# A change to a kernel

A Trainium2 kernel in raw Bass. Each change is traced through the code before it is run; then its result is given, and at the end why.

## The inputs

From the reference program:

~~~python
D_MODEL = 1024
BATCH = 1
SEQ = 2048
DEPTH = 1
DEC_BATCH = 8
DEC_SEQ = 1
PAST_LEN = 16384
PAGE_SIZE = 128
ML_HEADS = 4
ML_DK = D_MODEL // 8
ML_DV = D_MODEL // 8
ML_WIDTH = ML_HEADS * ML_DV
ML_QK_WIDTH = ML_HEADS * ML_DK
ML_CHUNK = 128
CM_HEADS = 4
CM_HEAD_DIM = D_MODEL // 8
CM_WIDTH = CM_HEADS * CM_HEAD_DIM
CM_CHUNK = 128
MIX_WIDTH = ML_WIDTH + CM_WIDTH
IN_SIZES = (ML_QK_WIDTH, ML_QK_WIDTH, ML_WIDTH, ML_WIDTH, ML_HEADS, ML_HEADS, CM_WIDTH, CM_WIDTH)
N_IN = sum(IN_SIZES)
D_FF = -(-8 * D_MODEL // (3 * 256)) * 256
N_MOD = 6
EPS = 1e-6
kernel_name = "hybrid_mlstm_chunkmlp_decode_step"
_drawn_inputs = setup_inputs
def setup_inputs(seed: int = 0) -> dict:
    key = jax.random.key(seed)
    ks = jax.random.split(key, 24)
    f = jnp.float32
    nrm = lambda k_, s: jax.random.normal(k_, s, f)
    inp = {}
    inp['x_prompt'] = nrm(ks[0], (BATCH, SEQ, D_MODEL))
    inp['x_sample'] = nrm(ks[1], (DEC_BATCH, DEC_SEQ, D_MODEL))
    inp['c_prompt'] = nrm(ks[2], (BATCH, D_MODEL))
    inp['c_sample'] = nrm(ks[3], (DEC_BATCH, D_MODEL))
    inp['state_mlstm_C'] = 0.5 * nrm(ks[4], (DEPTH, DEC_BATCH, ML_HEADS, ML_DV, ML_DK))
    inp['state_mlstm_n'] = 0.5 * nrm(ks[5], (DEPTH, DEC_BATCH, ML_HEADS, ML_DK))
    inp['state_mlstm_m'] = nrm(ks[6], (DEPTH, DEC_BATCH, ML_HEADS))
    inp['w_ada'] = nrm(ks[7], (DEPTH, D_MODEL, N_MOD * D_MODEL)) * D_MODEL ** -0.5
    inp['b_ada'] = 0.02 * nrm(ks[8], (DEPTH, N_MOD * D_MODEL))
    inp['g_norm1'] = 1.0 + 0.05 * nrm(ks[9], (DEPTH, D_MODEL))
    inp['w_in'] = nrm(ks[10], (DEPTH, D_MODEL, N_IN)) * D_MODEL ** -0.5
    f_bias = jnp.broadcast_to(jnp.linspace(3.0, 6.0, ML_HEADS, dtype=f), (DEPTH, ML_HEADS))
    i_bias = 0.1 * nrm(ks[11], (DEPTH, ML_HEADS))
    inp['b_gate'] = jnp.concatenate([i_bias, f_bias + 0.05 * nrm(ks[12], (DEPTH, ML_HEADS))], axis=-1)
    inp['g_mlstm_head'] = 1.0 + 0.05 * nrm(ks[13], (DEPTH, ML_HEADS, ML_DV))
    inp['ln_v_g'] = 1.0 + 0.05 * nrm(ks[14], (DEPTH, CM_HEADS, CM_HEAD_DIM))
    inp['ln_v_b'] = 0.02 * nrm(ks[15], (DEPTH, CM_HEADS, CM_HEAD_DIM))
    inp['w_s'] = nrm(ks[16], (DEPTH, CM_HEADS, CM_CHUNK, CM_CHUNK)) * CM_CHUNK ** -0.5
    inp['b_s'] = 1.0 + 0.1 * nrm(ks[17], (DEPTH, CM_HEADS, CM_CHUNK))
    inp['w_out'] = nrm(ks[18], (DEPTH, MIX_WIDTH, D_MODEL)) * MIX_WIDTH ** -0.5
    inp['g_norm2'] = 1.0 + 0.05 * nrm(ks[19], (DEPTH, D_MODEL))
    inp['w_gate_up'] = nrm(ks[20], (DEPTH, D_MODEL, 2 * D_FF)) * D_MODEL ** -0.5
    inp['w_down'] = nrm(ks[21], (DEPTH, D_FF, D_MODEL)) * D_FF ** -0.5
    inp['g_final'] = 1.0 + 0.05 * nrm(ks[22], (D_MODEL,))
    return inp
def setup_inputs(seed=0):
    import zlib
    import numpy as np
    out = dict(_drawn_inputs(seed))
    spreads = {}
    factors = {'g_mlstm_head': 4.37, 'ln_v_b': 2.856}
    for name, (base, spread) in spreads.items():
        noise = np.random.default_rng([zlib.crc32(name.encode()), seed]).standard_normal(out[name].shape)
        drawn = base * np.exp(spread * noise) if base else spread * noise
        out[name] = __import__('jax').numpy.asarray(drawn.astype(out[name].dtype))
    for name, factor in factors.items():
        out[name] = (out[name] * factor).astype(out[name].dtype)
    return out
~~~

## The kernel

This version passes the check below. Parts that the changes do not touch are left out, as marked.

~~~python
from contextlib import ExitStack
import concourse.bass as bass
from concourse import mybir
F32 = mybir.dt.float32
F32R = mybir.dt.float32r
BF16 = mybir.dt.bfloat16
ALU = mybir.AluOpType
ACT = mybir.ActivationFunctionType
AX = mybir.AxisListType
P = 128
D = 1024
KT = D // P
SEQ = 2048
BLK = 512
NBLK = SEQ // BLK
TT = BLK // P
H = 4
HW = H * P
NB = 8
R = NB + 1
NMOD = 6
DFF = 2816
FT = DFF // P
N_IN = 6 * HW + 2 * H
Q0, K0, V0, O0, GATE0 = 0, HW, 2 * HW, 3 * HW, 4 * HW
U0 = GATE0 + 2 * H
S0 = U0 + HW
EPS = 1e-6
QSCALE = float(P) ** -0.5
MASKED = -1.0e30
IN_COLS = [c0 + P * i for c0 in (V0, K0, Q0, S0, O0, U0) for i in range(H)]
N_WIN = len(IN_COLS)
N_OUT = KT
S_OUT = N_WIN
S_UP = S_OUT + N_OUT
S_DOWN = S_UP + 2 * FT
DOWN_K = [(0, 6), (6, 11), (11, 17), (17, 22)]
ND = len(DOWN_K)
# ... lines 39 to 45 left out
    def __init__(self, sem, per=0, before=0):
        self.sem, self.per, self.before = sem, per, before
    def at(self, blk, n):
        return blk * self.per + (self.before + n)
def hybrid_step(nc, x_prompt, x_sample, c_prompt, c_sample, state_C, state_n, state_m, w_ada, b_ada,
# ... lines 51 to 54 left out
    with ctx:
        base = 16512
        def place(name, shape, dt, at):
            return nc.alloc_sbuf_tensor_at(name, shape, dt, offset=base + at)
# ... lines 59 to 66 left out
        hT_hi, HT = new("hT_hi", [P, KT, BLK], F32R)
        hT_lo, _ = new("hT_lo", [P, KT, BLK], F32R)
        act_hi, U = new("act_hi", [P, FT, BLK], F32R)
        act_lo, _ = new("act_lo", [P, FT, BLK], F32R)
        x_sb, X = new("x_sb", [P, TT, D], F32)
        x1, X1 = new("x1", [P, TT, D], F32)
        work, WK = new("work", [P, 4, BLK], F32)
        raw, _ = new("raw", [P, 2, KT, P], F32)
        w_hi, WH = new("w_hi", [P, 2, KT, P], F32R)
        w_lo, WL = new("w_lo", [P, 2, KT, P], F32R)
        kb = 1024
# ... lines 78 to 86 left out
        rows = place("rows", [P, 8, BLK], F32, U + 32 * kb)
# ... lines 88 to 96 left out
        CT, _ = new("CT", [P, H, P], F32)
        NT, _ = new("NT", [P, H], F32)
# ... lines 99 to 109 left out
        ident, _ = new("ident", [P, P], F32)
# ... lines 111 to 121 left out
        dg, DG = new("dg", [P, TT, P], F32)
        junk = place("junk", [P, D], BF16, DG)
        ssum, _ = new("ssum", [P, 2, TT], F32)
        ssall, _ = new("ssall", [P, TT], F32)
        msq, _ = new("msq", [P, TT], F32)
        rrt, _ = new("rrt", [P, TT], F32)
        WD, _ = new("WD", [P, TT, H], F32)
        dd, _ = new("dd", [P, 4, H], F32)
        SS, _ = new("SS", [P, TT, H], F32)
# ... lines 131 to 133 left out
        MV, _ = new("MV", [P, TT, H, 2], F32)
# ... lines 135 to 153 left out
        s_y = beside("s_y", [D])
        assert s_off[0] <= TT * D * 4
        stage = place("stage", [P, 4, KT * 512], F32, U)
# ... lines 157 to 165 stand in the diff
        lnrow = place("lnrow", [NB, 2, HW], F32, X1 + 12 * kb)
        xs = place("xs", [R, D], F32, WK)
        tmp = place("tmp", [P, D], F32, WK + 4 * kb)
# ... lines 169 to 172 left out
        n0 = place("n0", [NB, H, P], F32, WL)
        bcx = place("bcx", [NB, 4, H, NB], F32, WL + 2 * kb)
        colq = place("colq", [P, 16, H, NB], F32, WL + 3 * kb)
        sm = {}
        sm_at = [WL + 5 * kb]
        for n, w in (("g", 8), ("bg", 8), ("nA", 4), ("e", 4), ("l", 4), ("lf", 4), ("mi", 4), ("m", 4),
                     ("m0", 4), ("em", 4), ("qk", 4), ("nq", 4), ("den", 4), ("den2", 4), ("quant", 16),
                     ("sums", 1), ("mean2", 1), ("r", 1), ("w00", 4), ("bs0", 4), ("mean", 4), ("var", 4),
# ... lines 181 to 187 stand in the diff
        T = bank[2:4]
        SP_, EP_, N1, N2 = bank[4:8]
        VST_BANK = [T[0], T[1], N1, N2]
        ML_BANK = [T[0], T[1], SP_, EP_]
# ... lines 192 to 194 left out
        def sem(name):
            if name not in sems:
                sems[name] = ctx.enter_context(nc.semaphore(name))
            return sems[name]
        def signal(name, per, before=0):
            return Signal(sem(name), per, before)
        raw_in = [signal(f"raw_in{i}", 16 * NSLAB // 2) for i in range(2)]
        hi_done = signal("hi_done", NSLAB)
# ... lines 203 to 208 stand in the diff
        ztr = signal("ztr", 2 * KT, 2)
        zadd = signal("zadd", 2 * KT, 2)
        x_in = signal("x_in", 16)
        x_next = signal("x_next", 1)
        squared = signal("squared", 4 * TT, TT)
        ms = signal("ms", 3, 1)
        rs = signal("rs", 3, 1)
        dg_done = signal("dg_done", 2, 1)
# ... lines 217 to 260 left out
        def each_head(ap, n=P):
            return ap.unsqueeze(2).broadcast_to([ap.shape[0], ap.shape[1], n])
# ... lines 263 to 267 left out
        N_ADA = NMOD * D // 512
# ... lines 269 to 271 left out
        thin_used = signal("thin_used", 0, 4)
# ... lines 273 to 276 left out
        def _(sp):
# ... lines 278 to 298 left out
            with sp.Fori(0, NBLK) as blk:
# ... lines 300 to 306 left out
                with sp.Fori(0, FT) as i:
                    for u in range(2):
                        sp.wait_ge(lo_done.sem, lo_done.at(blk, S_UP + u - 1) + i * 2)
                        sp.dma_start(raw[:, u, :, :], up_v[:, :, bass.ds(i * P + u * DFF, P)])\
                            .then_inc(raw_in[u].sem, 16)
                with sp.Fori(0, KT) as i:
                    for q, (k0, k1) in enumerate(DOWN_K):
                        sp.wait_ge(lo_done.sem, lo_done.at(blk, S_DOWN + q - 1) + i * ND)
# ... lines 315 to 321 left out
        def _(pool):
            pool.memset(half[:, :], -0.5).then_inc(sem("half_set"), 1)
            pool.memset(ident[:, :], 0.0).then_inc(sem("z_ident"), 1)
# ... lines 325 to 329 left out
            for m in (ident, identb):
                pool.affine_select(out=m[:, :], in_=m[:, :], compare_op=ALU.not_equal, fill=1.0, base=0,
                                   pattern=[[-1, P]], channel_multiplier=1).then_inc(sem("consts"), 1)
            pool.affine_select(out=mask[:, :], in_=mask[:, :], compare_op=ALU.is_ge, fill=MASKED, base=0,
                               pattern=[[1, P]], channel_multiplier=-1).then_inc(sem("consts"), 1)
            pool.affine_select(out=last_row[:, :], in_=last_row[:, :], compare_op=ALU.not_equal, fill=1.0,
                               base=-(P - 1), pattern=[[0, P]], channel_multiplier=1)\
                .then_inc(sem("consts"), 1)
            pool.affine_select(out=sel[:, :, :], in_=sel[:, :, :], compare_op=ALU.not_equal, fill=1.0,
                               base=0, pattern=[[-1, H], [0, P]], channel_multiplier=1)\
                .then_inc(sem("consts"), 1)
            pool.wait_ge(sem("ws_in"), 16)
            pool.affine_select(out=w_raw[:, :, :], in_=w_raw[:, :, :], compare_op=ALU.is_ge, fill=0.0,
                               base=0, pattern=[[0, H], [-1, P]], channel_multiplier=1)\
# ... lines 344 to 364 stand in the diff
                        pool.wait_ge(col_done.sem, col_done.at(blk, 1))
# ... lines 366 to 371 left out
                for src_done, src, root_done, roots, x, done in (
# ... lines 373 to 375 left out
                    power(root_done.sem, by_row(roots), by_row(src), TT * H, P)
                    pool.wait_ge(root_done.sem, root_done.at(blk, 1))
                    v = x[:, :, :, :].rearrange("p c h e -> p (c h) e")
                    pool.tensor_tensor(v, v, each_head(by_row(roots)), ALU.mult).then_inc(done.sem, 1)
# ... lines 380 to 382 left out
                if not last:
                    pool.wait_ge(zadd.sem, zadd.at(blk, KT))
                    pool.dma_start(x_sb[:, :, :], x_v[bass.ds(blk + 1, 1)].rearrange("o p i d -> p (o i) d"))\
                        .then_inc(x_in.sem, 16)
                    pool.wait_ge(x_in.sem, x_in.at(blk, 32))
                    pool.sem_inc(x_next.sem, 1)
# ... lines 389 to 396 left out
                if not last:
                    pool.sem_inc(x1_free.sem, 1)
# ... lines 399 to 405 stand in the diff
            pool_block(NBLK - 1, True)
            pool.dma_start(m_prompt[0].rearrange("o h -> h o"), mst[0:H, 0:1]).then_inc(sem("fin_out"), 16)
            pool.wait_ge(sem("fin_set"), 1)
            pool.dma_start(C_prompt[0, 0].rearrange("h e d -> e h d"),
                           work[:, 0].rearrange("p (h d) -> p h d", h=H)).then_inc(sem("fin_out"), 16)
            pool.dma_start(n_prompt[0, 0], work[0:H, 1, 0:P]).then_inc(sem("fin_out"), 16)
            pool.wait_ge(sem("fin_out"), 48)
        @block.scalar
        def _(act):
            def fetch(name, dst, src, single=False):
                act.dma_start(dst, src, allow_slow_non_contiguous=single).then_inc(sem(name), 16)
            act.wait_ge(sem("c_in"), 16)
            act.wait_ge(sem("cp_in"), 16)
            act.activation(xs[:, :], xs[:, :], ACT.Silu).then_inc(sem("c_silu"), 1)
# ... lines 420 to 436 left out
            fetch("srow_in", lnrow[:, 0, :], ln_g.rearrange("o h e -> o (h e)").broadcast_to([NB, HW]))
            fetch("srow_in", lnrow[:, 1, :], ln_b.rearrange("o h e -> o (h e)").broadcast_to([NB, HW]))
            fetch("srow_in", sm["bg"][:, :], b_gate.broadcast_to([NB, 2 * H]))
            fetch("srow_in", sm["m0"][:, :], state_m[0])
# ... lines 441 to 448 stand in the diff
                act.activation(tmp[0:NB, :], xs[0:NB, :], ACT.Square, accum_out=sm["sums"][:, :])\
# ... lines 450 to 455 stand in the diff
            act.activation(sm["l"][:, :], sm["e"][:, :], ACT.Ln, bias=1.0).then_inc(sem("ls"), 1)
            act.wait_ge(sem("wargs"), 1)
            act.activation(sm["quant"][:, 4:12], sm["quant"][:, 4:12], ACT.Exp).then_inc(sem("wexp"), 1)
            act.activation(sm["em"][:, :], sm["m"][:, :], ACT.Exp, scale=-1.0).then_inc(sem("wexp"), 1)
            fetch("thin_out", m_sample[0], sm["m"][:, :])
            act.activation(proj[:, U0:U0 + 2 * HW], proj[:, U0:U0 + 2 * HW], ACT.Gelu_apprx_tanh)\
                .then_inc(sem("gelus"), 1)
            act.wait_ge(sem("oTs"), 1)
# ... lines 464 to 469 stand in the diff
            fetch("thin_out", vs_sample[0].rearrange("b s h e -> (b s) (h e)"), proj[:, S0:S0 + HW])
            act.wait_ge(sem("thin_out"), 64)
            def split_hi(blk, s, used=True, j=0):
                act.wait_ge(raw_in[s % 2].sem, raw_in[s % 2].at(blk, 16 * (s // 2 + 1)) + j * 8)
# ... lines 474 to 488 stand in the diff
                act.activation(work[:, 2 + k % 2], NT_BANK[k % 4][:, :], ACT.Identity,
                               scale=a_col[:, k:k + 1], bias=b_col[:, k:k + 1]).then_inc(h32.sem, 1)
            def mix_slab(blk, s):
                h = s % H
                dst, f, scale = [(vT, ACT.Copy, 1.0), (kT, ACT.Copy, 1.0), (qT, ACT.Copy, QSCALE),
# ... lines 494 to 496 left out
                act.activation(dst[:, h, :], G[s % 2][:, :], f, scale=scale).then_inc(evac.sem, 1)
            def gate_log(blk):
                act.wait_ge(row_n.sem, row_n.at(blk, 1))
                act.activation(rows[0:H, 3, :], rows[0:H, 2, :], ACT.Exp).then_inc(row_e.sem, 1)
                act.wait_ge(row_e.sem, row_e.at(blk, 1))
                act.activation(rows[0:H, 4, :], rows[0:H, 3, :], ACT.Ln, bias=1.0).then_inc(row_l.sem, 1)
# ... lines 503 to 512 left out
            def chunk_a(blk, c):
# ... lines 514 to 516 left out
                act.activation(k_tm[:, :, :], T[0][:, :], ACT.Copy).then_inc(ktm_done.sem, 1)
# ... lines 518 to 524 left out
            def act_block(blk, last):
                for step in PRE + MIX:
# ... lines 527 to 530 left out
                    elif step == "GV":
                        act.wait_ge(evac.sem, evac.at(blk, 4 * H))
                        act.activation(vsT[:, :, :], vsT[:, :, :], ACT.Gelu_apprx_tanh)\
                            .then_inc(gv_done.sem, 1)
                    elif step == "SO":
                        act.wait_ge(evac.sem, evac.at(blk, 5 * H))
                        act.activation(sigT[:, :, :], sigT[:, :, :], ACT.Sigmoid).then_inc(so_done.sem, 1)
# ... lines 538 to 541 left out
                    elif step[:-1] == "V":
                        c = int(step[1])
                        act.wait_ge(vtr.sem, vtr.at(blk, c + 1))
                        act.activation(v_tm[:, c], T[c % 2][:, :], ACT.Copy).then_inc(vtm_done.sem, 1)
# ... lines 546 to 558 left out
                squares(blk, 0, x1, D - 2 * P, D, 1)
                for k in range(KT):
                    norm_tile(blk, 0, k, A2, modT[:, 3 * KT:4 * KT])
                with act.Fori(0, FT) as i:
# ... lines 563 to 569 stand in the diff
                        .then_inc(act_hi_done.sem, 1)
# ... lines 571 to 586 stand in the diff
                    split_four(1, i * (2 * ND))
                    out_gate(blk, i, 1, S_DOWN + 2 * ND, 2 * ND, KT, modT, 5 * KT)
                    split_four(2, i * (2 * ND))
                    out_gate(blk, i, 2, S_DOWN + 3 * ND, 2 * ND, KT, modT, 5 * KT)
# ... lines 591 to 596 left out
                squares(blk, 1 if last else 2, x1)
            def out_gate(blk, i, u, done, step, first, gates, g0):
                act.wait_ge(slab_used.sem, slab_used.at(blk, done) + i * step)
                act.wait_ge(ztr.sem, ztr.at(blk, first + u - 1) + i * 2)
                act.activation(work[:, u % 2], G[u % 2][:, :], ACT.Copy,
# ... lines 602 to 609 stand in the diff
                act_block(blk, False)
            act_block(NBLK - 1, True)
            act.wait_ge(sem("s_done"), 1)
            fetch("ys_out", y_sample.rearrange("b s d -> (b s) d"), s_y[0:NB, :])
            act.wait_ge(sem("ys_out"), 16)
        @block.vector
        def _(ve):
# ... lines 617 to 619 left out
            def link(ins):
                at["n"] += 1
                ins.then_inc(chain.sem, 1)
                if at["blk"] is None:
                    ve.wait_ge(chain.sem, at["n"])
                else:
                    ve.wait_ge(chain.sem, chain.at(at["blk"], at["n"]))
            def round_off(n):
                while at["n"] < n:
                    k = min(n - at["n"], 100)
                    ve.sem_inc(chain.sem, k)
# ... lines 631 to 640 left out
            link(ve.memset(mst[:, :], 0.0))
            ve.wait_ge(sem("consts"), 5)
# ... lines 643 to 648 stand in the diff
                    ve.wait_ge(thin_used.sem, thin_used.at(0, u + 1) + i * 2)
                    m = mod[:, bass.ds(i * 1024 + u * 512, 512)]
                    ve.tensor_tensor(m, G[u][0:R, :], m, ALU.add).then_inc(thin_ev.sem, 1)
# ... lines 652 to 660 left out
            ve.tensor_copy(cmb_rh[0:1, :, :], N2[0:1, :]).then_inc(sem("rsum_set"), 1)
# ... lines 662 to 675 left out
            def sample_norm(sums, mean, root, gain):
                ve.wait_ge(sem(sums), 1)
                ve.tensor_scalar(sm["mean2"][:, :], sm["sums"][:, :], 1.0 / D, EPS, ALU.mult, ALU.add)\
                    .then_inc(sem(mean), 1)
                ve.wait_ge(sem(root), 1)
# ... lines 681 to 696 left out
            for j, (c, n) in enumerate(thin_in_cols):
                ve.wait_ge(thin_used.sem, thin_used.at(0, TH_IN + j + 1))
                link(ve.tensor_copy(proj[:, c:c + n], G[(TH_IN + j) % 2][0:NB, 0:n]))
                ve.sem_inc(thin_ev.sem, 1)
            q8, k8, v8 = (proj[:, c:c + HW] for c in (Q0, K0, V0))
# ... lines 702 to 708 stand in the diff
            ve.wait_ge(sem("ls"), 1)
            link(ve.scalar_tensor_tensor(out=sm["lf"][:, :], in0=g[:, H:2 * H], scalar=0.0,
                                         in1=sm["l"][:, :], op0=ALU.min, op1=ALU.subtract))
            link(ve.tensor_tensor(sm["mi"][:, :], sm["lf"][:, :], sm["m0"][:, :], ALU.add))
            link(ve.tensor_tensor(sm["m"][:, :], sm["mi"][:, :], g[:, 0:H], ALU.max))
            ve.tensor_tensor(wi8, sm["mi"][:, :], sm["m"][:, :], ALU.subtract)
            ve.tensor_tensor(wg8, g[:, 0:H], sm["m"][:, :], ALU.subtract).then_inc(sem("wargs"), 1)
# ... lines 716 to 723 left out
            link(ve.scalar_tensor_tensor(out=sm["den"][:, :], in0=sm["nq"][:, :], scalar=QSCALE, in1=wi8,
                                         op0=ALU.mult, op1=ALU.mult))
            link(ve.tensor_tensor(sm["den2"][:, :], sm["den"][:, :], s8, ALU.add))
            link(ve.scalar_tensor_tensor(out=sm["den"][:, :], in0=sm["den2"][:, :], scalar=-1.0,
                                         in1=sm["den2"][:, :], op0=ALU.mult, op1=ALU.max))
# ... lines 729 to 740 left out
            ve.wait_ge(sem("bc_ps"), 1)
            ve.tensor_copy(colq[:, 12:16, :, :].rearrange("p a h b -> p (a h b)"), EP_[:, 0:4 * H * NB])
# ... lines 743 to 762 stand in the diff
            link(ve.scalar_tensor_tensor(out=colq[:, 5], in0=colq[:, 2], scalar=QSCALE, in1=wiT,
                                         op0=ALU.mult, op1=ALU.mult))
            link(ve.tensor_tensor(colq[:, 6], colq[:, 4], colq[:, 5], ALU.add))
            link(ve.tensor_tensor(colq[:, 11], colq[:, 6], rdT, ALU.mult))
            ve.tensor_tensor(colq[:, 7], colq[:, 11], colq[:, 11], ALU.mult).then_inc(sem("sqml"), 1)
# ... lines 768 to 783 stand in the diff
            for h in range(H):
# ... lines 785 to 800 stand in the diff
            ve.wait_ge(sem("thin_out"), 64)
            def split_lo(blk, s, j=0):
                ve.wait_ge(hi_done.sem, hi_done.at(blk, s + 1) + j)
                ve.tensor_tensor(w_lo[:, s % 2], raw[:, s % 2], w_hi[:, s % 2].bitcast(F32),
                                 ALU.subtract).then_inc(lo_done.sem, 1)
# ... lines 806 to 823 stand in the diff
                    split_vector(hT_hi[:, k, :], hT_lo[:, k, :], work[:, 2 + k % 2])\
                        .then_inc(h_ready.sem, 1)
# ... lines 826 to 835 left out
            def gate_scans(blk, between):
# ... lines 837 to 847 left out
                for c in range(TT):
                    t = slice(c * P, (c + 1) * P)
                    last = (c + 1) * P - 1
# ... lines 851 to 860 left out
            def decays(blk):
                ve.wait_ge(wd_ps.sem, wd_ps.at(blk, 1))
                link(ve.tensor_copy(WD[:, :, :].rearrange("p c h -> p (c h)"), T[1][:, 0:TT * H]))
                ve.sem_inc(wd_done.sem, 1)
# ... lines 865 to 895 left out
            def vs_stats(blk, between):
# ... lines 897 to 908 left out
                mean = MV[:, :, :, 0].rearrange("p c h -> p (c h)")
# ... lines 910 to 919 left out
            def gate_u(blk, h):
                ve.wait_ge(evac.sem, evac.at(blk, 5 * H + h + 1))
# ... lines 922 to 957 left out
                add(blk, first + 6, src, 0, 6 * P)
                add(blk, first + 7, src, 1, 7 * P)
            handlers = {"R1": gate_sum, "COL": gate_columns, "WD": decays, "CMS": spatial}
# ... lines 961 to 967 stand in the diff
                raw_ps = s_ps[:, 0, 0:n, :, :]
                link(ve.tensor_copy(raw_ps, ps[:, 0:n * 2 * NB].rearrange("p (k v b) -> p k v b", v=2, b=NB)))
                link(ve.tensor_tensor(out, raw_ps[:, :, 0, :], raw_ps[:, :, 1, :], ALU.add))
# ... lines 971 to 990 left out
            def sample_up():
                halves(SP_, FT, s_g[:, :, :])
                halves(EP_, FT, s_u[:, :, :])
                ve.sem_inc(sem("s_up"), 1)
# ... lines 995 to 997 left out
            def ve_block(blk, last):
# ... lines 999 to 1023 left out
                diagonals(blk, 0)
                norm_tiles(blk, 0, range(KT))
# ... lines 1026 to 1035 stand in the diff
                                     act_hi[:, bass.ds(i, 1), :].bitcast(F32), ALU.subtract)\
                        .then_inc(act_ready.sem, 1)
                if not last:
                    diagonals(blk, 1)
                ve.wait_ge(slab_used.sem, slab_used.at(blk, S_DOWN))
# ... lines 1041 to 1064 left out
            ve.tensor_copy(work[0:H, 1, 0:P], T[1][0:H, 0:P]).then_inc(sem("fin_set"), 1)
# ... lines 1066 to 1070 left out
        def _(pe):
            mm = pe.matmul
            pe.sem_inc(thin_used.sem, 4)
            pe.wait_ge(sem("consts"), 5)
# ... lines 1075 to 1092 left out
            pe.transpose(T[1][:, 0:NPR], prm[:, :], ident[0:NPR, 0:NPR]).then_inc(sem("prm_ps"), 1)
# ... lines 1094 to 1106 left out
            pe.wait_ge(thin_ev.sem, thin_ev.at(0, N_ADA))
# ... lines 1108 to 1126 left out
            pe.wait_ge(sem("proj_set"), 1)
# ... lines 1128 to 1135 left out
            pe.wait_ge(sem("oTs"), 1)
            pe.wait_ge(sem("sel8_set"), 1)
            for b in range(NB):
                if b >= 2:
                    pe.wait_ge(sem("C_upd"), b - 1)
# ... lines 1141 to 1154 stand in the diff
            pe.sem_inc(ztr.sem, 2)
            def product(out, slot, rhs_hi, rhs_lo, tiles, start=True, stop=True, before_tile=None):
                for n, (k, r) in enumerate(tiles):
                    if before_tile is not None:
                        before_tile(k)
                    last = n == len(tiles) - 1
# ... lines 1161 to 1179 left out
            def norm_out(blk, n, x_tiles, ks):
                pe.wait_ge(dg_done.sem, dg_done.at(blk, n + 1))
# ... lines 1182 to 1281 left out
            def mix_slab(blk, s):
                slab_ready(blk, s)
                pe.wait_ge(evac.sem, evac.at(blk, max(s - 1, 0)))
                product(G[s % 2][:, :], s % 2, hT_hi, hT_lo, every).then_inc(slab_used.sem, 1)
            def to_tokens(blk, ev, u, n_ev, j=0):
                pe.wait_ge(evac.sem, evac.at(blk, n_ev) + j)
# ... lines 1288 to 1305 left out
                to_tokens(blk, first + 7, 1, e0 + 8)
            pe.sem_inc(zadd.sem, 2)
# ... lines 1308 to 1313 stand in the diff
            norm_out(0, -1, x_sb, range(KT))
            def pe_block(blk, last):
# ... lines 1316 to 1329 left out
                def out_gemm(n, u, i):
                    slab_ready(blk, S_OUT + n, i * 2)
                    pe.wait_ge(evac.sem, evac.at(blk, S_OUT + n - 1) + i * 2)
# ... lines 1333 to 1346 left out
                with pe.Fori(0, FT // 2) as half_i:
                    for pair in range(2):
# ... lines 1349 to 1354 stand in the diff
                            pe.wait_ge(sem("s_h_set"), 1)
                            ins = sample_product(s_columns(SP_, pair, n), 0, s_h, every)
                        ins.then_inc(slab_used.sem, 1)
                        slab_ready(blk, S_UP + 2 * pair + 1, slabs)
                        pe.wait_ge(gated.sem, gated.at(blk, pair) + n)
# ... lines 1360 to 1363 left out
                def down_gemm(n, u, i):
                    pe.wait_ge(evac.sem, evac.at(blk, N_WIN + N_OUT + FT + n - 1) + i * 2)
# ... lines 1366 to 1390 left out
            pe.transpose(T[1][0:H, 0:P], NT[:, :], ident[:, :]).then_inc(sem("fin_ps"), 1)
# ... lines 1392 to 1418 left out
~~~

## The check

Each version is built for the chip and then run in the instruction-level simulator with its race detector on. The run must end, and the outputs must be finite and agree with the reference within bounds. A version can fail by a data race, a semaphore race, a deadlock, NaN or inf, wrong values, a read of memory that it has not written, or a refusal by the build. The simulator fills memory that was never written with NaN and refuses most reads of bytes that still belong to an earlier tile. The race detector takes semaphore waits and drains, with what follows from them, as order. Queue order serves between TensorE's matmuls and transposes, except in the row-tile case below; on another engine it does not order a compute instruction's write after an earlier compute instruction's read, whatever the distance. It also counts as data races, when nothing orders them, two engines on one PSUM bank and 32-partition quadrant, reads included; two matmuls from different row tiles of one tiling mode into one bank and quadrant; and two Pool instructions in which different Q7 cores both read or both write the same 16 partitions, the cores being counted from each operand's start partition. A wait on an engine's compute instruction covers its earlier compute instructions. Most reads of SBUF or PSUM bytes last written under another tensor's name are refused, padding included.

## Change 1, to the kernel above

~~~diff
--- before.py
+++ after.py
@@ -157,9 +157,9 @@
         proj = place("proj", [NB, N_IN], F32, U + 64 * kb)
         mod = place("mod", [R, NMOD * D], F32, HT)
         hTs = place("hTs", [P, KT, R], F32, HT + 24 * kb)
-        mixTs = place("mixTs", [P, 2 * H, NB], F32, HT + 26 * kb)
+        mixTs = place("mixTs", [P, 2 * H, NB], F32, WL + 7 * kb)
         prm = place("prm", [NPR, P], F32, HT + 27 * kb)
-        C0 = place("C0", [P, NB, H, P], F32, X)
+        C0 = place("C0", [P, NB, H, P], F32, U + 48 * kb)
         hrow = place("hrow", [NB, D], F32, X1)
         g1b = place("g1b", [NB, D], F32, X1 + 4 * kb)
         sel8 = place("sel8", [NB, NB, P], F32, X1 + 8 * kb)
@@ -181,7 +181,7 @@
                      ("rv", 4)):
             sm[n] = place("sm_" + n, [NB, w], F32, sm_at[0])
             sm_at[0] += 32 if w <= 8 else 64
-        assert sm_at[0] <= WL + 8 * kb
+        assert sm_at[0] <= WL + 7 * kb
         assert base + top[0] <= 229344, top[0]
         bank = [ctx.enter_context(nc.psum_tensor(f"bank{i}", [P, 512], F32)) for i in range(8)]
         G = bank[0:2]
@@ -203,6 +203,7 @@
         lo_done = signal("lo_done", NSLAB)
         slab_used = signal("slab_used", NSLAB, 1)
         evac = signal("evac", N_WIN + N_OUT + FT + KT, 1)
+        silu_done = signal("silu_done", FT, 1)
         gated = signal("gated", FT, 1)
         act_hi_done = signal("act_hi_done", FT)
         act_ready = signal("act_ready", FT)
@@ -344,21 +345,21 @@
                 .then_inc(sem("ws_masked"), 1)
             def power(done, out, src, width, rows):
                 pool.tensor_tensor(out, src, half[0:rows, 0:width], ALU.pow).then_inc(done, 1)
-            pool.wait_ge(sem("half_set"), 1)
-            pool.wait_ge(sem("ms1s"), 1)
-            power(sem("r1s"), sm["r"][:, :], sm["mean2"][:, :], 1, NB)
-            pool.wait_ge(sem("msml"), 1)
-            power(sem("rmls"), colq[:, 9].rearrange("p h b -> p (h b)"),
-                  colq[:, 8].rearrange("p h b -> p (h b)"), H * NB, P)
-            pool.wait_ge(sem("vars"), 1)
-            power(sem("rvs"), sm["rv"][:, :], sm["var"][:, :], H, NB)
             x_v = x_prompt[0].rearrange("(b i p) d -> b p i d", p=P, i=TT)
             y_v = y_prompt[0].rearrange("(b i p) d -> b p i d", p=P, i=TT)
-            pool.wait_ge(sem("thin_out"), 64)
             pool.dma_start(x_sb[:, :, :], x_v[0]).then_inc(x_in.sem, 16)
             def root(blk, n):
                 pool.wait_ge(ms.sem, ms.at(blk, n + 1))
                 power(rs.sem, rrt[:, :], msq[:, :], TT, P)
+            pool.wait_ge(sem("half_set"), 1)
+            root(0, -1)
+            pool.wait_ge(sem("ms1s"), 1)
+            power(sem("r1s"), sm["r"][:, :], sm["mean2"][:, :], 1, NB)
+            pool.wait_ge(sem("vars"), 1)
+            power(sem("rvs"), sm["rv"][:, :], sm["var"][:, :], H, NB)
+            pool.wait_ge(sem("msml"), 1)
+            power(sem("rmls"), colq[:, 9].rearrange("p h b -> p (h b)"),
+                  colq[:, 8].rearrange("p h b -> p (h b)"), H * NB, P)
             def pool_block(blk, last):
                 for c in range(TT):
                     if c == 0:
@@ -399,7 +400,7 @@
             def sample_root(n):
                 pool.wait_ge(sem("s_mean"), n)
                 power(sem("s_root"), s_r[:, :], s_ms[:, :], NB, P)
-            root(0, -1)
+            pool.wait_ge(sem("thin_out"), 64)
             pool.sem_inc(x1_free.sem, 1)
             with pool.Fori(0, NBLK - 1) as blk:
                 pool_block(blk, False)
@@ -441,8 +442,18 @@
             fetch("srow_in", n0[:, :, :], state_n[0])
             fetch("srow_in", sm["w00"][:, :], w_s[:, :, 0, 0].broadcast_to([NB, H]), True)
             fetch("srow_in", sm["bs0"][:, :], b_s[:, :, 0].broadcast_to([NB, H]), True)
-            fetch("C_in", C0[:, :, :, :], state_C[0].rearrange("b h e d -> e b h d"))
             fetch("gf_in", g_fin[:, :], g_final.rearrange("(o d) -> o d", o=1).broadcast_to([P, D]))
+            def squares(blk, n, x_tiles, c0=0, c1=D, part=0, rows=range(TT)):
+                if n >= 0:
+                    act.wait_ge(ms.sem, ms.at(blk, n))
+                before = {-1: -TT, 0: part * TT, 1: 2 * TT, 2: 3 * TT}[n]
+                for i in rows:
+                    if n >= 0 or i > 0:
+                        act.wait_ge(squared.sem, squared.at(blk, before + i))
+                    act.activation(junk[:, c0:c1], x_tiles[:, i, c0:c1], ACT.Square,
+                                   accum_out=ssum[:, part, i:i + 1]).then_inc(squared.sem, 1)
+            act.wait_ge(x_in.sem, 16)
+            squares(0, -1, x_sb)
             act.wait_ge(sem("cT_ps"), 1)
             fetch("xs_in", xs[0:NB, :], x_sample.rearrange("b s d -> (b s) d"))
             def sample_squares(done):
@@ -450,6 +461,8 @@
                     .then_inc(done, 1)
             act.wait_ge(sem("xs_in"), 16)
             sample_squares(sem("ss1s"))
+            act.wait_ge(thin_used.sem, thin_used.at(0, N_ADA + 4))
+            fetch("C_in", C0[:, :, :, :], state_C[0].rearrange("b h e d -> e b h d"))
             act.wait_ge(sem("nAs"), 1)
             act.activation(sm["e"][:, :], sm["nA"][:, :], ACT.Exp).then_inc(sem("es"), 1)
             act.wait_ge(sem("es"), 1)
@@ -464,6 +477,16 @@
             act.activation(colq[:, 10], colq[:, 1], ACT.Sigmoid).then_inc(sem("sigs"), 1)
             act.wait_ge(sem("n_new"), 1)
             fetch("thin_out", n_sample[0], n0[:, :, :])
+            act.wait_ge(sem("wv_set"), 1)
+            for b in range(NB):
+                act.wait_ge(sem("qkb"), b + 1)
+                if b > 0:
+                    act.wait_ge(sem("C_upd"), b)
+                for h in range(H):
+                    ins = act.activation(tmp[:, HW + h * P:HW + (h + 1) * P],
+                                         bank[4 + b % 2][:, h * P:(h + 1) * P], ACT.Copy,
+                                         scale=colq[:, 3, h, b:b + 1])
+                ins.then_inc(sem("vk_set"), 1)
             act.wait_ge(sem("C_upd"), NB)
             fetch("thin_out", C_sample[0].rearrange("b h e d -> e b h d"), C0[:, :, :, :])
             act.wait_ge(sem("vs_new"), 1)
@@ -474,15 +497,6 @@
                 if used:
                     act.wait_ge(slab_used.sem, slab_used.at(blk, s - 1) + j)
                 act.activation(w_hi[:, s % 2], raw[:, s % 2], ACT.Copy).then_inc(hi_done.sem, 1)
-            def squares(blk, n, x_tiles, c0=0, c1=D, part=0):
-                if n >= 0:
-                    act.wait_ge(ms.sem, ms.at(blk, n))
-                before = {-1: -TT, 0: part * TT, 1: 2 * TT, 2: 3 * TT}[n]
-                for i in range(TT):
-                    if n >= 0 or i > 0:
-                        act.wait_ge(squared.sem, squared.at(blk, before + i))
-                    act.activation(junk[:, c0:c1], x_tiles[:, i, c0:c1], ACT.Square,
-                                   accum_out=ssum[:, part, i:i + 1]).then_inc(squared.sem, 1)
             def norm_tile(blk, n, k, a_col, b_col):
                 act.wait_ge(trx.sem, trx.at(blk, n * KT + k + 1))
                 act.wait_ge(h_ready.sem, h_ready.at(blk, n * KT + k - 1))
@@ -563,7 +577,7 @@
                     split_hi(blk, S_UP + 1, j=i * 2)
                     act.wait_ge(slab_used.sem, slab_used.at(blk, S_UP + 1) + i * 2)
                     act.wait_ge(gated.sem, gated.at(blk, 0) + i)
-                    act.activation(work[:, 2], G[0][:, :], ACT.Silu).then_inc(evac.sem, 1)
+                    act.activation(work[:, 2], G[0][:, :], ACT.Sigmoid).then_inc(evac.sem, 1)
                     split_hi(blk, S_UP + 2, j=i * 2)
                     act.wait_ge(gated.sem, gated.at(blk, 1) + i)
                     act.activation(act_hi[:, bass.ds(i, 1), :], work[:, 3:4, :], ACT.Copy)\
@@ -571,16 +585,17 @@
                 if last:
                     act.wait_ge(sem("s_up"), 1)
                     act.activation(s_g[:, :, :], s_g[:, :, :], ACT.Silu).then_inc(sem("s_silu"), 1)
-                else:
-                    act.wait_ge(x_next.sem, x_next.at(blk, 1))
-                    squares(blk, 1, x_sb)
                 def split_four(n, j=0):
                     for q in range(ND):
                         split_hi(blk, S_DOWN + ND * n + q + 1, j=j)
                 def next_tiles(ks):
                     for k in ks if not last else ():
                         norm_tile(blk, 1, k, A1, modT[:, 0:KT])
-                split_four(0)
+                for q in range(ND):
+                    split_hi(blk, S_DOWN + q + 1)
+                    if q < 2 and not last:
+                        act.wait_ge(x_next.sem, x_next.at(blk, 1))
+                        squares(blk, 1, x_sb, rows=(2 * q, 2 * q + 1))
                 next_tiles(range(4))
                 out_gate(blk, 0, 0, S_DOWN + ND, 2 * ND, KT, modT, 5 * KT)
                 with act.Fori(0, 3) as i:
@@ -602,8 +617,6 @@
                                scale=gates[:, bass.ds(i * 2 + (g0 + u), 1)]).then_inc(evac.sem, 1)
             split_hi(0, 0, used=False)
             split_hi(0, 1, used=False)
-            act.wait_ge(x_in.sem, 16)
-            squares(0, -1, x_sb)
             for k in range(KT):
                 norm_tile(0, -1, k, A1, modT[:, 0:KT])
             with act.Fori(0, NBLK - 1) as blk:
@@ -643,6 +656,20 @@
             ve.tensor_copy(sel8[:, :, :], each_head(ident[0:NB, 0:NB])).then_inc(sem("sel8_set"), 1)
             ve.wait_ge(sem("cT_ps"), 1)
             ve.tensor_copy(hTs[:, :, :], T[0][:, 0:KT * R]).then_inc(sem("cT_set"), 1)
+            def mean_square(blk, n):
+                ve.wait_ge(squared.sem, squared.at(blk, {-1: 0, 0: 2 * TT, 1: 3 * TT, 2: 4 * TT}[n]))
+                sums = ssum[:, 0, :]
+                if n == 0:
+                    link(ve.tensor_tensor(ssall[:, :], ssum[:, 0, :], ssum[:, 1, :], ALU.add))
+                    sums = ssall[:, :]
+                ve.tensor_scalar(msq[:, :], sums, 1.0 / D, EPS, ALU.mult, ALU.add).then_inc(ms.sem, 1)
+                ve.wait_ge(rs.sem, rs.at(blk, n + 1))
+            def diagonals(blk, n):
+                mean_square(blk, n)
+                ve.tensor_tensor(dg[:, :, :], ident[:, :].unsqueeze(1).broadcast_to([P, TT, P]),
+                                 each_head(rrt[:, :]), ALU.mult).then_inc(dg_done.sem, 1)
+            ve.wait_ge(sem("consts"), 5)
+            diagonals(0, -1)
             ve.wait_ge(sem("bada_in"), 16)
             with ve.Fori(0, N_ADA // 2) as i:
                 for u in range(2):
@@ -702,7 +729,7 @@
             by_head = lambda a: a.rearrange("b (h e) -> b h e", h=H)
             wi8, wg8, s8, rd8 = (sm["quant"][:, 4 * i:4 * i + 4] for i in (1, 2, 0, 3))
             g = sm["g"]
-            ve.tensor_copy(sm["den"][:, :], sm["m0"][:, :]).then_inc(sem("proj_set"), 1)
+            ve.sem_inc(sem("proj_set"), 1)
             link(ve.tensor_tensor(g[:, :], proj[:, GATE0:GATE0 + 2 * H], sm["bg"][:, :], ALU.add))
             ve.scalar_tensor_tensor(out=sm["nA"][:, :], in0=g[:, H:2 * H], scalar=-1.0, in1=g[:, H:2 * H],
                                     op0=ALU.mult, op1=ALU.min).then_inc(sem("nAs"), 1)
@@ -743,20 +770,37 @@
             ve.wait_ge(sem("vo_ps"), 1)
             ve.tensor_copy(colq[:, 0:2, :, :].rearrange("p a h b -> p (a h b)"), N2[:, 0:2 * H * NB])\
                 .then_inc(sem("oTs"), 1)
-            link(ve.tensor_copy(sm["mean2"][:, :], sm["sums"][:, :]))
+            ve.wait_ge(sem("oTs"), 1)
             sT, wiT, wgT, rdT = (colq[:, 12 + i] for i in range(4))
-            link(ve.tensor_tensor(colq[:, 3], colq[:, 0], wgT, ALU.mult))
+            ve.tensor_tensor(colq[:, 3], colq[:, 0], wgT, ALU.mult).then_inc(sem("wv_set"), 1)
+            vs8, u8 = proj[:, S0:S0 + HW], proj[:, U0:U0 + HW]
+            ta, tb = tmp[0:NB, 0:HW], tmp[0:NB, HW:2 * HW]
+            ve.wait_ge(sem("gelus"), 1)
+            link(ve.tensor_reduce(sm["mean"][:, :], by_head(vs8), AX.X, ALU.add))
+            link(ve.tensor_scalar(sm["den"][:, :], sm["mean"][:, :], 1.0 / P, None, ALU.mult))
+            link(ve.tensor_tensor(by_head(vs8), by_head(vs8), each_head(sm["den"][:, :]), ALU.subtract))
+            link(ve.tensor_tensor(ta, vs8, vs8, ALU.mult))
+            link(ve.tensor_reduce(sm["mean"][:, :], by_head(ta), AX.X, ALU.add))
+            ve.tensor_scalar(sm["var"][:, :], sm["mean"][:, :], 1.0 / P, EPS, ALU.mult, ALU.add)\
+                .then_inc(sem("vars"), 1)
+            ve.wait_ge(sem("rvs"), 1)
+            link(ve.tensor_tensor(by_head(vs8), by_head(vs8), each_head(sm["rv"][:, :]), ALU.mult))
+            link(ve.tensor_tensor(vs8, vs8, lnrow[:, 0, :], ALU.mult))
+            link(ve.tensor_tensor(vs8, vs8, lnrow[:, 1, :], ALU.add))
+            ve.sem_inc(sem("vs_new"), 1)
+            link(ve.tensor_tensor(by_head(ta), by_head(vs8), each_head(sm["w00"][:, :]), ALU.mult))
+            link(ve.tensor_tensor(by_head(tb), by_head(ta), each_head(sm["bs0"][:, :]), ALU.add))
+            ve.tensor_tensor(ta, tb, u8, ALU.mult).then_inc(sem("hcm"), 1)
             ve.wait_ge(sem("C_in"), 16)
             for b in range(NB):
                 ve.wait_ge(sem("qkb"), b + 1)
                 Qb = T[b % 2][:, :].rearrange("p (h d) -> p h d", h=H)
-                Kb = bank[4 + b % 2][:, :].rearrange("p (h d) -> p h d", h=H)
                 t0 = tmp[:, 0:HW].rearrange("p (h d) -> p h d", h=H)
                 t1 = tmp[:, HW:2 * HW].rearrange("p (h d) -> p h d", h=H)
                 link(ve.tensor_tensor(t0, C0[:, b], Qb, ALU.mult))
                 ve.tensor_reduce(colq[:, 2, :, b], t0, AX.X, ALU.add)
-                ve.tensor_tensor(C0[:, b], C0[:, b], each_head(wiT[:, :, b]), ALU.mult)
-                link(ve.tensor_tensor(t1, Kb, each_head(colq[:, 3, :, b]), ALU.mult))
+                link(ve.tensor_tensor(C0[:, b], C0[:, b], each_head(wiT[:, :, b]), ALU.mult))
+                ve.wait_ge(sem("vk_set"), b + 1)
                 ve.tensor_tensor(C0[:, b], C0[:, b], t1, ALU.add).then_inc(sem("C_upd"), 1)
             ve.wait_ge(sem("C_upd"), NB)
             ve.tensor_tensor(colq[:, 4], colq[:, 0], sT, ALU.mult)
@@ -768,16 +812,6 @@
             ve.wait_ge(sem("ssml_ps"), 1)
             ve.tensor_scalar(colq[:, 8].rearrange("p h b -> p (h b)"), N1[:, 0:H * NB], 1.0 / P, EPS,
                              ALU.mult, ALU.add).then_inc(sem("msml"), 1)
-            vs8, u8 = proj[:, S0:S0 + HW], proj[:, U0:U0 + HW]
-            ta, tb = tmp[0:NB, 0:HW], tmp[0:NB, HW:2 * HW]
-            ve.wait_ge(sem("gelus"), 1)
-            link(ve.tensor_reduce(sm["mean"][:, :], by_head(vs8), AX.X, ALU.add))
-            link(ve.tensor_scalar(sm["den"][:, :], sm["mean"][:, :], 1.0 / P, None, ALU.mult))
-            link(ve.tensor_tensor(by_head(vs8), by_head(vs8), each_head(sm["den"][:, :]), ALU.subtract))
-            link(ve.tensor_tensor(ta, vs8, vs8, ALU.mult))
-            link(ve.tensor_reduce(sm["mean"][:, :], by_head(ta), AX.X, ALU.add))
-            ve.tensor_scalar(sm["var"][:, :], sm["mean"][:, :], 1.0 / P, EPS, ALU.mult, ALU.add)\
-                .then_inc(sem("vars"), 1)
             ve.wait_ge(sem("rmls"), 1)
             ve.wait_ge(sem("sigs"), 1)
             link(ve.tensor_tensor(colq[:, 6], colq[:, 11], colq[:, 9], ALU.mult))
@@ -785,16 +819,8 @@
                 ve.scalar_tensor_tensor(out=mixTs[:, h, :], in0=colq[:, 6, h, :],
                                         scalar=prmT[:, PR_HEAD + h:PR_HEAD + h + 1],
                                         in1=colq[:, 10, h, :], op0=ALU.mult, op1=ALU.mult)
-            ve.wait_ge(sem("rvs"), 1)
-            link(ve.tensor_tensor(by_head(vs8), by_head(vs8), each_head(sm["rv"][:, :]), ALU.mult))
-            link(ve.tensor_tensor(vs8, vs8, lnrow[:, 0, :], ALU.mult))
-            link(ve.tensor_tensor(vs8, vs8, lnrow[:, 1, :], ALU.add))
-            ve.sem_inc(sem("vs_new"), 1)
-            link(ve.tensor_tensor(by_head(ta), by_head(vs8), each_head(sm["w00"][:, :]), ALU.mult))
-            link(ve.tensor_tensor(by_head(tb), by_head(ta), each_head(sm["bs0"][:, :]), ALU.add))
-            ve.tensor_tensor(ta, tb, u8, ALU.mult).then_inc(sem("hcm"), 1)
             ve.wait_ge(sem("hcm_ps"), 1)
-            link(ve.tensor_copy(mixTs[:, H:2 * H, :].rearrange("p h b -> p (h b)"), T[0][:, 0:H * NB]))
+            link(ve.tensor_copy(mixTs[:, H:2 * H, :].rearrange("p h b -> p (h b)"), N2[:, 64:64 + H * NB]))
             link(ve.tensor_copy(s_mix[:, :, 0, :], mixTs[:, :, :]))
             ve.tensor_tensor(s_mix[:, :, 1, :], mixTs[:, :, :], s_mix[:, :, 0, :].bitcast(F32), ALU.subtract)\
                 .then_inc(sem("s_mix_set"), 1)
@@ -806,18 +832,6 @@
             def split_vector(dst_hi, dst_lo, src):
                 link(ve.tensor_copy(dst_hi, src))
                 return ve.tensor_tensor(dst_lo, src, dst_hi.bitcast(F32), ALU.subtract)
-            def mean_square(blk, n):
-                ve.wait_ge(squared.sem, squared.at(blk, {-1: 0, 0: 2 * TT, 1: 3 * TT, 2: 4 * TT}[n]))
-                sums = ssum[:, 0, :]
-                if n == 0:
-                    link(ve.tensor_tensor(ssall[:, :], ssum[:, 0, :], ssum[:, 1, :], ALU.add))
-                    sums = ssall[:, :]
-                ve.tensor_scalar(msq[:, :], sums, 1.0 / D, EPS, ALU.mult, ALU.add).then_inc(ms.sem, 1)
-                ve.wait_ge(rs.sem, rs.at(blk, n + 1))
-            def diagonals(blk, n):
-                mean_square(blk, n)
-                ve.tensor_tensor(dg[:, :, :], ident[:, :].unsqueeze(1).broadcast_to([P, TT, P]),
-                                 each_head(rrt[:, :]), ALU.mult).then_inc(dg_done.sem, 1)
             def norm_tiles(blk, n, ks):
                 for k in ks:
                     ve.wait_ge(h32.sem, h32.at(blk, n * KT + k + 1))
@@ -961,7 +975,6 @@
             long_handlers = {"R3": gate_scans, "VST": vs_stats, "ML": finish_heads}
             split_lo(0, 0)
             split_lo(0, 1)
-            diagonals(0, -1)
             norm_tiles(0, -1, range(KT))
             round_off(TH_CHAIN)
             def halves(ps, n, out):
@@ -1026,10 +1039,12 @@
                 if last:
                     sample_norm2()
                 with ve.Fori(0, FT) as i:
-                    for u in range(2):
-                        split_lo(blk, S_UP + u + 1, j=i * 2)
+                    split_lo(blk, S_UP + 1, j=i * 2)
+                    ve.wait_ge(evac.sem, evac.at(blk, N_WIN + N_OUT + 1) + i)
+                    ve.tensor_tensor(work[:, 2], work[:, 2], G[0][:, :], ALU.mult).then_inc(silu_done.sem, 1)
+                    split_lo(blk, S_UP + 2, j=i * 2)
                     ve.wait_ge(slab_used.sem, slab_used.at(blk, S_UP + 2) + i * 2)
-                    ve.wait_ge(evac.sem, evac.at(blk, N_WIN + N_OUT + 1) + i)
+                    ve.wait_ge(silu_done.sem, silu_done.at(blk, 1) + i)
                     ve.tensor_tensor(work[:, 3], work[:, 2], G[1][:, :], ALU.mult).then_inc(gated.sem, 1)
                     ve.wait_ge(act_hi_done.sem, act_hi_done.at(blk, 1) + i)
                     ve.tensor_tensor(act_lo[:, bass.ds(i, 1), :], work[:, 3:4, :],
@@ -1141,14 +1156,15 @@
                 mm(T[b % 2][:, :], sel8[:, b, :], proj[:, Q0:Q0 + HW], start=True, stop=True)
                 mm(bank[4 + b % 2][:, :], sel8[:, b, :], proj[:, K0:K0 + HW], start=True, stop=True)\
                     .then_inc(sem("qkb"), 1)
+                if b == 1:
+                    pe.wait_ge(sem("hcm"), 1)
+                    for h in range(H):
+                        ins = pe.transpose(N2[:, 64 + h * NB:64 + (h + 1) * NB], tmp[0:NB, h * P:(h + 1) * P],
+                                           ident[0:NB, 0:NB])
+                    ins.then_inc(sem("hcm_ps"), 1)
             pe.wait_ge(sem("sqml"), 1)
             mm(N1[:, 0:H * NB], onerow[:, :], colq[:, 7].rearrange("p h b -> p (h b)"), start=True,
                stop=True).then_inc(sem("ssml_ps"), 1)
-            pe.wait_ge(sem("hcm"), 1)
-            for h in range(H):
-                ins = pe.transpose(T[0][:, h * NB:(h + 1) * NB], tmp[0:NB, h * P:(h + 1) * P],
-                                   ident[0:NB, 0:NB])
-            ins.then_inc(sem("hcm_ps"), 1)
             pe.wait_ge(sem("s_mix_set"), 1)
             pe.wait_ge(sem("thin_out"), 64)
             pe.sem_inc(slab_used.sem, 1)
@@ -1308,6 +1324,7 @@
             pe.sem_inc(h_ready.sem, 2)
             pe.sem_inc(evac.sem, 1)
             pe.sem_inc(gated.sem, 1)
+            pe.sem_inc(silu_done.sem, 1)
             pe.sem_inc(ct_done.sem, 1)
             handlers = {"R1": gates, "COL": columns, "WD": decays, "VST": vs_tokens, "CMS": spatial,
                         "ML": finish_heads}
@@ -1349,6 +1366,7 @@
                         slabs, n = half_i * 4, half_i * 2
                         slab_ready(blk, S_UP + 2 * pair, slabs)
                         pe.wait_ge(evac.sem, evac.at(blk, N_WIN + N_OUT + pair) + n)
+                        pe.wait_ge(silu_done.sem, silu_done.at(blk, pair) + n)
                         ins = product(G[0][:, :], 0, hT_hi, hT_lo, every,
                                       before_tile=lambda k: pe.wait_ge(h_ready.sem, h_ready.at(blk, k + 1)))
                         if last:
~~~

### Trace

**Step 1. The hunks in order.**
- Layout: `mixTs` moves from HT+26 kb to WL+7 kb, `C0` from X to U+48 kb. The `sm` assert tightens to WL+7 kb.
- New signal `silu_done` (per FT, before 1).
- Pool: the x load loses its `thin_out` wait and `root(0, -1)` moves to the front. The roots now run r1s, rvs, rmls; `thin_out` is waited before `x1_free`.
- ScalarE prologue: `squares(0, -1, x_sb)` moves early, and `C_in` is fetched after `thin_used`.
- ScalarE gains an eight-trip loop that writes `tmp[:, HW:2*HW]` from banks 4 and 5 and increments `vk_set`.
- ScalarE blocks: Silu becomes Sigmoid, and the squares are interleaved with `split_hi`.
- VectorE: `diagonals(0, -1)` moves early, the `proj_set` copy becomes a `sem_inc`, and `wv_set` is added. The vs8/ta/tb work moves ahead of the C loop, whose t1 product is removed.
- VectorE: hcm is evacuated from N2[:, 64:96]. FT loop: an extra multiply increments `silu_done`.
- TensorE: the hcm transposes move inside the C loop at b == 1, into N2. `silu_done` is primed and waited on.

**Step 2. Space and `C0`.** `C0` takes 8·4·128·4 = 16 KiB, U+48 to U+64 kb. `stage` is 4·4096·4 = 64 KiB from U, so `C0` is its slot 3. `proj` starts at U+64 kb, clear of it. The new wait is `thin_used.at(0, N_ADA + 4)` = 4+16 = 20, that is, slabs 0 to 15 used, slot 3 last by slab 15 if slabs rotate modulo 4. Twelve ada slabs and seven input pieces would end at slab 18, in slot 2. The slot code is left out, so this rests on that rotation.

**Step 3. Can the `C_in` wait hang?** The input slabs need the sample norm, which needs `ss1s`; ScalarE issues that before the wait. VectorE's evacuation of those slabs waits on nothing later from ScalarE. No cycle appears.

**Step 4. Early x path.** Pool issues the load, ScalarE waits for `x_in` 16 and squares four rows, and VectorE waits for `squared` 4 and computes `msq`. Pool's `root(0, -1)` waits for `ms` 1 and follows `half_set`. `dg` overlays `junk`, but the `squared` wait precedes the dg write through rs. VectorE waits for `consts` before it reads `ident`. Every consumer has its producer ahead of it.

**Step 5. Pool's new root order.** VectorE now increments `vars` before the C loop and `msml` after it. Pool waits ms1s, vars, msml, the same order, so that swap is consistent.

**Step 6. The new ScalarE loop, first trip.** Its waits are `wv_set` ≥ 1, `qkb` ≥ 1, and, only for b > 0, `C_upd` ≥ b. At b = 0 it writes `tmp[:, HW + h * P:HW + (h + 1) * P]`, columns 512 to 1023 on all 128 partitions.

Who else uses those bytes then? VectorE has `tb = tmp[0:NB, HW:2 * HW]`. It increments `wv_set` first, and only afterwards runs `link(ve.tensor_tensor(by_head(tb), by_head(ta), ...))` and `ve.tensor_tensor(ta, tb, u8, ALU.mult).then_inc(sem("hcm"), 1)`. Does any wait put trip 0 of ScalarE after `hcm`?
- `wv_set` precedes the tb write in VectorE's stream.
- `qkb` = 1 comes from TensorE's b = 0 matmuls; TensorE's `hcm` wait stands after the b = 1 matmuls.
- `gelus`, `sigs` and the `C_upd` waits do not help: the first two are ScalarE's own, and the last is absent at b = 0.
- `n_new` is set in unprinted code. Every VectorE line from the `oTs` copy through `hcm` is printed and none increments it, so it comes from elsewhere and does not follow the tb access.

So ScalarE's write of `tmp[0:8, 512:1024]` and VectorE's write and read of `tb` are unordered. VectorE also spends a round trip through Pool's `rvs` before tb, while ScalarE needs its sigmoid, `n_new`, `wv_set` and `qkb`. This is a data race by the printed lines.

**Step 7. The other half of `tmp`.** TensorE at b == 1 runs `pe.transpose(N2[...], tmp[0:NB, h * P:(h + 1) * P], ...)`, reading `ta` in columns 0 to 511. VectorE at b = 0 waits for `C_in` and `qkb` ≥ 1, then writes `t0 = tmp[:, 0:HW]`. Does it wait for `hcm_ps`? That wait is printed only after the C loop. The first `qkb` increment precedes the transposes, so t0 can overwrite `ta` before or while it is read. This is a second race, with lost hcm values as its effect.

**Step 8. Later trips of the C loop.** Trip b = 1 on ScalarE waits for `C_upd` 1, whose VectorE add read t1; trip 7 waits for `C_upd` 7. VectorE waits for `vk_set` b+1 before the add. TensorE reuses banks 4 and 5 at b ≥ 2 after `C_upd` b−1, which follows `vk_set` b−1, so the bank read is covered. N2 is bank 7 and its old contents were evacuated before `oTs`; no clash there.

**Step 9. `mixTs` in `w_lo`.** WL+7 kb lies in slot 1 of `w_lo` (WL+4 to WL+8 kb). The last read of `mixTs` is the subtraction that increments `s_mix_set`. VectorE then waits for `thin_out`, and `split_lo(0, 1)` waits only for `hi_done` 2. The printed ScalarE side of `split_hi(0, 1, used=False)` waits on `raw_in`, not on `s_mix_set`. Queue order does not cover write-after-read on VectorE. Unless the unprinted load of slabs 0 and 1 is gated, this is another race; it is met later anyway.

**Step 10. Gate loop.** Sigmoid times G[0] gives silu. VectorE multiplies in place after `evac`, and `silu_done` starts at 1 and reaches 2 on the first trip, matching `at(0, 1)`. TensorE waits for `silu_done.at(blk, pair) + n` before it rewrites G[0]: trip 0 needs 1, trip 1 needs 2, the last needs 22. Each instruction has one PSUM input. ScalarE rewrites `work[:, 2]` only after `gated`. These close.

**Step 11. Weighing.** Steps 6 and 7 both follow from printed waits on any schedule, in the prologue, before the step 9 hazard and before any output comparison. The forecast is that the race detector reports `tmp` first: ScalarE's `vk` write against VectorE's `tb`, or VectorE's `t0` write against TensorE's transposes. Wrong values would be a consequence, not the first report.

Verdict before the run: it fails with a data race (chance of passing: 3 in 100).

### Result

The version failed with a data race.

~~~text
RaceCondition: Single-core race (core 0)
WRITE(tmp_146) without proper synchronization with prior op WRITE(tmp_146) which is Activation instruction #38, but this WRITE is only synchronized with Activation instructions through #35.
Prior Instruction I-663 : ACT Activation wait:S[qkb]>=1 out=[dt.float32@tmp_146_set+512:[[1024, 128], [1, 128]]] in=[dt.float32@bank4_set:[[512, 128], [1, 128]], 0, dt.float32@colq_153_set+96:[[512, 128], [1, 1]], 0] func=ActivationFunctionType.Copy 
Current Instruction I-2107 : DVE TensorTensor wait:S[ve_chain]>=35 out=[dt.float32@tmp_146_set+512:[[1024, 8], [1, 512]]] in=[dt.float32@tmp_146_set:[[1024, 8], [1, 512]], dt.float32@sm_bs0_173_set:[[4, 8], [1, 4], [0, 128]]] op=AluOpType.add  update:S[ve_chain]++1
~~~

## Trying a fix

Step 6 found this: Activation #38 (I-663, `qkb` ≥ 1) is trip 0's fourth head copy at `tmp`+512; I-2107 is VectorE's unordered `tb` write, covered through #35. ScalarE must wait for `hcm`. Steps 7 and 9 likewise require `hcm_ps` before `t0`, and `s_mix_set` before `split_lo`.

~~~diff
--- before.py
+++ after.py
@@ -479,4 +479,5 @@
             fetch("thin_out", n_sample[0], n0[:, :, :])
             act.wait_ge(sem("wv_set"), 1)
+            act.wait_ge(sem("hcm"), 1)
             for b in range(NB):
                 act.wait_ge(sem("qkb"), b + 1)
@@ -793,4 +794,5 @@
             ve.tensor_tensor(ta, tb, u8, ALU.mult).then_inc(sem("hcm"), 1)
             ve.wait_ge(sem("C_in"), 16)
+            ve.wait_ge(sem("hcm_ps"), 1)
             for b in range(NB):
                 ve.wait_ge(sem("qkb"), b + 1)
@@ -826,4 +828,5 @@
                 .then_inc(sem("s_mix_set"), 1)
             ve.wait_ge(sem("thin_out"), 64)
+            ve.wait_ge(sem("s_mix_set"), 1)
             def split_lo(blk, s, j=0):
                 ve.wait_ge(hi_done.sem, hi_done.at(blk, s + 1) + j)
~~~

`hcm` completes after the last `tb` read, and `hcm_ps` after the `ta` reads, so both halves of `tmp` are handed over. No cycle appears: `hcm` needs only `gelus` and `rvs`, and TensorE reaches the transposes at b = 1 without a `C_upd` wait. The third wait names an increment already issued. No space or count changes. The remaining risk is a hidden race on the moved `C0` or in left-out lines. Chance of passing: 80 in 100.

The patched version passed the check.

The pass confirms that the patched waits leave no race the check reports; it was not run on a chip. I-663 is not the "fourth head copy": `tmp`+512 is `HW + h * P` at h = 0. The patch cures the fault but gives up trip 0's overlap with the `vs8` work. The `hcm_ps` and `s_mix_set` waits were not tested alone, and the latter rests on a left-out slab load.

## Why change 1 failed

The check's rule decides: two engines' accesses to the same bytes, at least one of them a write, need an order that waits or drains give, directly or through what follows from them. Before the change VectorE itself wrote `t1`, and the `ta`/`tb` work followed `ve.wait_ge(sem("C_upd"), NB)`.

A chip can be harmed too: the Trainium skill's architecture overview says engines run in parallel and synchronize only through semaphores. Either engine may overwrite the other's product, spoiling the decode mix or `C0`. Not run.

The trace in hindsight. The forecast was right, and step 6 decided it.

Step 7's second race also stands in the printed lines. No run shows it, and the patched version guards it with `hcm_ps`. Step 9's `mixTs` hazard rested on a left-out slab load; the patched version waits for `s_mix_set`, so the result leaves open whether that wait was needed. Step 2 assumed the left-out slot rotation, and step 6 left the source of `n_new` partly to unseen code.

To carry over. When a product moves to another engine and a block sharing its scratch moves ahead of the loop, compare the first trip's waits with that block's last access, especially where the loop's reuse wait is guarded by `if b > 0`. Check also that the scratch's other readers finish before the loop overwrites it.
